# A change to a kernel

A Trainium2 kernel in raw Bass. Each change is traced through the code before it is run; then its result is given, and at the end why.

## The inputs

From the reference program:

~~~python
D_MODEL = 1024
BATCH = 1
SEQ = 256
DEPTH = 2
HEAD_DIM = 64
DIL_PATTERNS = ((128, 1), (512, 4), (2048, 16))
DIL_HEADS_PER_GROUP = 4
DIL_HEADS = len(DIL_PATTERNS) * DIL_HEADS_PER_GROUP
DIL_QBLOCK = 64
NA_HEADS = 8
GRID_W = 64
NA_ROWS_MAX = 8
NA_COLS = 16
NA_QCOLS = 16
D_FF = 2816
ROPE_THETA = 10000.0
RMS_EPS = 1e-6
NEG_INF = -1e30
DIL_QKV = 3 * DIL_HEADS * HEAD_DIM
NA_QKV = 3 * NA_HEADS * HEAD_DIM
IN_WIDTH = DIL_QKV + NA_QKV + 2 * D_MODEL
kernel_name = 'hybrid_dilated_neighbourhood_macaron'
_drawn_inputs = setup_inputs
def setup_inputs(seed: int = 0) -> dict:
    key = jax.random.key(seed)
    ks = jax.random.split(key, 14)
    f32 = jnp.float32
    def normal(k, shape, scale):
        return jax.random.normal(k, shape, f32) * scale
    def gain(k, shape):
        return 1.0 + 0.05 * jax.random.normal(k, shape, f32)
    return {
        'x': normal(ks[0], (BATCH, SEQ, D_MODEL), 1.0),
        'ffn1_norm': gain(ks[1], (DEPTH, D_MODEL)),
        'ffn1_w_up': normal(ks[2], (DEPTH, D_MODEL, 2 * D_FF), D_MODEL ** -0.5),
        'ffn1_w_down': normal(ks[3], (DEPTH, D_FF, D_MODEL), D_FF ** -0.5),
        'mix_norm': gain(ks[4], (DEPTH, D_MODEL)),
        'w_in': normal(ks[5], (DEPTH, D_MODEL, IN_WIDTH), D_MODEL ** -0.5),
        'na_rel_bias': normal(ks[6], (DEPTH, NA_HEADS, 2 * NA_ROWS_MAX - 1, 2 * NA_COLS - 1), 0.1),
        'w_branch_a': normal(ks[7], (DEPTH, DIL_HEADS_PER_GROUP * HEAD_DIM, D_MODEL), (DIL_HEADS_PER_GROUP * HEAD_DIM) ** -0.5),
        'w_branch_b': normal(ks[8], (DEPTH, NA_HEADS * HEAD_DIM, D_MODEL), (NA_HEADS * HEAD_DIM) ** -0.5),
        'w_out': normal(ks[9], (DEPTH, D_MODEL, D_MODEL), D_MODEL ** -0.5),
        'ffn2_norm': gain(ks[10], (DEPTH, D_MODEL)),
        'ffn2_w_up': normal(ks[11], (DEPTH, D_MODEL, 2 * D_FF), D_MODEL ** -0.5),
        'ffn2_w_down': normal(ks[12], (DEPTH, D_FF, D_MODEL), D_FF ** -0.5),
        'final_norm': gain(ks[13], (D_MODEL,)),
    }
def setup_inputs(seed=0):
    import zlib
    import numpy as np
    out = dict(_drawn_inputs(seed))
    spreads = {}
    factors = {'mix_norm': 3.63, 'na_rel_bias': 3.984}
    for name, (base, spread) in spreads.items():
        noise = np.random.default_rng([zlib.crc32(name.encode()), seed]).standard_normal(out[name].shape)
        drawn = base * np.exp(spread * noise) if base else spread * noise
        out[name] = jnp.asarray(drawn.astype(out[name].dtype))
    for name, factor in factors.items():
        out[name] = (out[name] * factor).astype(out[name].dtype)
    return out
~~~

## The kernel

This version passes the check below. Parts that the changes do not touch are left out, as marked.

~~~python
from contextlib import ExitStack
import concourse.bass as bass
import numpy as np
from concourse import mybir
ALU = mybir.AluOpType
ACT = mybir.ActivationFunctionType
F32 = mybir.dt.float32
F32R = mybir.dt.float32r
P = 128
SEQ = 256
TT = SEQ // P
D = 1024
KT = D // P
DEPTH = 2
D_FF = 2816
HD = 64
HALF = HD // 2
# ... lines 18 to 21 left out
NA_HEADS = 8
HEADS = DIL_HEADS + NA_HEADS
GRID_W = 64
NA_COLS = 16
REL_ROWS, REL_COLS = 15, 31
DIL_W = DIL_HEADS * HD
STRIDE = DIL_PATTERNS[1][1]
RUN = SEQ // STRIDE
# ... lines 30 to 35 left out
NB = 512
UNIT = 2048
RING = 3
FC = 256
CHUNKS = D_FF // FC
F_UNITS = 3 * CHUNKS
M_UNITS = 30
L_UNITS = 2 * F_UNITS + M_UNITS
F1_AT, M_AT, F2_AT = 0, F_UNITS, F_UNITS + M_UNITS
assert F_UNITS % RING == 0 and M_UNITS % RING == 0
PHASES = 3
# ... lines 47 to 49 left out
V_AT, VC_AT, NQ_AT, G_AT, BA_AT, BB_AT, O_AT = 6, 8, 9, 15, 23, 24, 26
# ... lines 51 to 57 left out
C_SIN = C_COS + TT * HALF
C_IDENT = C_SIN + TT * HALF
C_ALL = C_IDENT + P
# ... lines 61 to 78 left out
def build(nc, x_in, gains, w_up, w_down, w_in, rel_bias, w_a, w_b, w_out, consts, out):
    bias_rows = nc.dram_tensor("bias_rows", [DEPTH, P, NA_HEADS, BIAS_ROWS, GRID_W], F32, kind="Internal").ap()
    with ExitStack() as ctx:
        def sb(name, shape, dt=F32):
            return ctx.enter_context(nc.sbuf_tensor(name, shape, dt))
        def sem(name):
            return ctx.enter_context(nc.semaphore(name))
        raw = [sb(f"raw{i}", [P, UNIT]) for i in range(RING)]
        w_hi = [sb(f"w_hi{i}", [P, UNIT], F32R) for i in range(RING)]
# ... lines 88 to 93 stand in the diff
        kT = sb("kT", [P, PAIRS, SEQ])
        v = sb("v", [P, TT, HEADS * HD])
        qk_raw = sb("qk_raw", [P, TT, NB])
        gates = sb("gates", [P, TT, 2 * D])
        bias = sb("bias", [P, NA_HEADS, BIAS_ROWS, GRID_W])
        cst = sb("cst", [P, C_ALL])
        hT_hi = sb("hT_hi", [P, 2, SEQ], F32R)
        hT_lo = sb("hT_lo", [P, 2, SEQ], F32R)
# ... lines 102 to 115 left out
        wait_carrier = sb("wait_carrier", [P, 1])
        credits = sb("credits", [P, 2 * RING])
        flat_gates = gates[:, :, :].rearrange("p t n -> p (t n)")
        xg = flat_gates[:, 0:TT * D].rearrange("p (t n) -> p t n", t=TT)
# ... lines 120 to 130 left out
        na_mask = cst[:, C_NAMASK:C_COS]
        cos = cst[:, C_COS:C_SIN].rearrange("p (t d) -> p t d", t=TT)
        sin = cst[:, C_SIN:C_IDENT].rearrange("p (t d) -> p t d", t=TT)
        ident = cst[:, C_IDENT:C_ALL]
        mean_sq4, rstd, half_rstd, half_rstd2, minus_half, eps4 = (stat[:, i, :] for i in range(6))
# ... lines 136 to 142 stand in the diff
        SC = (6, 7)
        PT, OB = 2, 3
        YT = (6, 7, 2)
# ... lines 146 to 162 stand in the diff
        xg_ready = sem("xg_ready")
        xT_done = sem("xT_done")
        xT_hi = sem("xT_hi")
        xT_lo = sem("xT_lo")
        squares_done = sem("squares_done")
# ... lines 168 to 171 left out
        up_done = sem("up_done")
# ... lines 173 to 214 left out
        GROUP4 = ((0, 0), (1, 0), (0, 1), (1, 1))
        GROUP_END = ((0, 0), (0, 1), (1, 0), (1, 1))
        LAST = DEPTH * PHASES
        def groups(ph):
            return GROUP_END if ph == LAST else GROUP4
        def residues(rows):
            return rows.rearrange("(j r) d -> r j d", r=STRIDE)
        def stream_part(tile, r):
            at = r * RUN % P
            return tile[at:at + RUN, r * RUN // P, :]
        def yT_parts(yT, j):
            dst = yT[:, 2 * j:2 * j + 2, :]
            src = bank[YT[j]][:, :].rearrange("p (f s) -> p f s", f=2)
            if j == 0:
                return dst, src
            return dst.rearrange("p f (r j) -> p f r j", r=STRIDE), src.rearrange("p f (j r) -> p f r j", r=STRIDE)
        def keys(h):
            return P if GROUP_HEADS <= h < DIL_HEADS else SEQ
# ... lines 233 to 238 stand in the diff
            def unit(n, slot, parts):
# ... lines 240 to 247 stand in the diff
                    to = place[:, :].rearrange("p (k n) -> p k n", n=2 * FC)
                    for g in range(2):
                        cols = src[:, :, 4 * a:4 * a + 4, g * D_FF:(g + 1) * D_FF]
                        yield to[:, :, g * FC:(g + 1) * FC], cols[l, :, :, bass.ts(c, FC)]
                return parts
            def rows_unit(w, l, k0):
                src = w.rearrange("l (k p) n -> l p k n", p=P)
# ... lines 255 to 264 left out
            def cols_unit(l, c0, a):
                src = w_in.rearrange("l (k p) n -> l p k n", p=P)
                def parts(place):
                    to = place[:, :].rearrange("p (k n) -> p k n", n=NB)
# ... lines 269 to 272 left out
            def qk_unit(l, g, a):
                src = w_in.rearrange("l (k p) n -> l p k n", p=P)
                w = GROUP_HEADS * HD
                def parts(place):
                    to = place[:, :].rearrange("p (k n) -> p k n", n=NB)
                    for j in range(2):
                        c0 = j * DIL_W + g * w
                        yield to[:, :, j * w:(j + 1) * w], src[l, :, 4 * a:4 * a + 4, c0:c0 + w]
                return parts
            def last_v_unit(l):
                src = w_in.rearrange("l (k p) n -> l p k n", p=P)
                c0 = 2 * DIL_W + NB
                def parts(place):
                    to = place[:, :].rearrange("p (k n) -> p k n", n=DIL_W - NB)
# ... lines 287 to 306 stand in the diff
                n0 = l * L_UNITS + M_AT
                m = 0
                for g in range(GROUPS):
                    for a in range(2):
                        unit(n0 + m, m % RING, qk_unit(l, g, a))
                        m += 1
                for a in range(2):
                    unit(n0 + m, m % RING, cols_unit(l, 2 * DIL_W, a))
                    m += 1
                unit(n0 + m, m % RING, last_v_unit(l))
                m += 1
                for i in range(7):
                    for a in range(2):
                        unit(n0 + m, m % RING, cols_unit(l, NA_AT + i * NB, a))
# ... lines 321 to 334 stand in the diff
                sp.dma_start(residues(out)[r, :, :], stream_part(xg, r)).then_inc(out_written, 16)
            sp.wait_ge(out_written, 16 * STRIDE)
        @block.gpsimd
        def _(pool):
            for tile, number in ((minus_half, -0.5), (eps4, 4 * EPS)):
                pool.memset(tile, number).then_inc(numbers_set, 1)
            def norm_factors(ph):
# ... lines 342 to 350 left out
                pool.tensor_tensor(half_rstd2, rstd, half_rstd, ALU.mult).then_inc(rstd_ready, 1)
            pool.wait_ge(numbers_set, 2)
            norm_factors(0)
            for l in range(DEPTH):
                for a in range(2):
                    for r in range(BIAS_ROWS):
# ... lines 357 to 359 left out
                        pool.dma_start(dst, src).then_inc(bias_spread, 16)
            pool.wait_ge(consts_loaded, 16)
            for l in range(DEPTH):
# ... lines 363 to 371 left out
                pool.tensor_tensor(oh, oh, wts, ALU.mult).then_inc(mix_part, 1)
# ... lines 373 to 378 left out
                norm_factors(l * PHASES + 2)
                if l < DEPTH - 1:
                    norm_factors(l * PHASES + 3)
            for t in range(TT):
                pool.wait_ge(end_mean, t + 1)
# ... lines 384 to 395 stand in the diff
                turn = l * (L_UNITS // RING) + (at + u) // RING + 1
# ... lines 397 to 432 stand in the diff
            def feed_forward(l, f, at):
                ph = l * PHASES + 2 * f
                ff = l * 2 + f
                if ph > 0:
                    input_begin(ph)
                input_end(l, ph, at)
                def tanh(c):
                    for t in range(TT):
                        if t == 0:
                            act.wait_ge(up_done, ff * CHUNKS + c + 1)
                        else:
                            unit_used(act, l, at, *((1, None) if isinstance(c, int) and c == 0 else (0, c)))
                        act.activation(tanh_g[:, t, :], bank[UP[t]][:, 0:FC], ACT.Tanh,
                                       scale=half_rstd[:, t:t + 1]).then_inc(tanh_done, 1)
                def hT_upper(c):
                    for t in range(TT):
                        toks = slice(t * P, (t + 1) * P)
                        act.wait_ge(hT_done, ff * 2 * CHUNKS + c * 2 + t + 1)
                        act.activation(hT_hi[:, :, toks], bank[HT[t]][:, 0:2 * P].rearrange("p (k s) -> p k s", k=2),
                                       ACT.Copy).then_inc(hT_hi_done, 1)
                act.wait_ge(rstd_ready, ph + 1)
                tanh(0)
                with act.Fori(1, CHUNKS) as c:
                    hi(l, at, 0, c)
                    hi(l, at, 1, c)
                    hT_upper(c - 1)
                    hi(l, at, 2, c)
                    tanh(c)
                next_hi(l, f, at, 0)
                hT_upper(CHUNKS - 1)
                next_hi(l, f, at, 1)
            def mixer(l):
# ... lines 465 to 467 left out
                for m in range(M_UNITS):
# ... lines 469 to 507 left out
                    for j, i in enumerate(QK_CHUNKS):
                        if m == chunk_steps(i)[-1] + 2:
                            act.wait_ge(qkT_done, l * 5 + j + 1)
                            for s in range(2):
# ... lines 512 to 521 left out
                                act.activation(dst, ft, ACT.Copy, scale=HD ** -0.5 if is_q else 1.0).then_inc(qkT_read, 1)
# ... lines 523 to 525 left out
                    if m == Y_AT:
                        for j in range(3):
                            act.wait_ge(yT_done, l * 3 + j + 1)
                            dst, src = yT_parts(yT_hi, j)
                            act.activation(dst, src, ACT.Copy).then_inc(yT_hi_done, 1)
                    if m == O_AT - 1:
                        for g, (t, n) in enumerate(GROUP4):
                            act.wait_ge(mT_done, l * 4 + g + 1)
# ... lines 534 to 550 stand in the diff
                feed_forward(l, 1, F2_AT)
            for g in range(4):
                sum_squares(LAST, g)
            for t in range(TT):
                act.wait_ge(result_ready, t + 1)
                r = t * P // RUN + 1
                act.dma_start(residues(out)[r, :, :], stream_part(xg, r)).then_inc(out_written, 16)
            act.wait_ge(out_written, 16 * STRIDE)
        @block.vector
        def _(dve):
            for i in range(2 * RING):
                dve.memset(credits[:, i:i + 1], 0.0).then_inc((lo_done, split_free)[i % 2], 1)
            def lo(l, at, u, c=None):
                slot = (at + u) % RING
                n = l * L_UNITS + at + u
                if c is not None:
                    n = n + c * 3
                dve.wait_ge(hi_done, n + 1)
                dve.tensor_tensor(w_lo[slot][:, :], raw[slot][:, :], w_hi[slot][:, :].bitcast(F32),
# ... lines 570 to 620 stand in the diff
            def feed_forward(l, f, at):
                ph = l * PHASES + 2 * f
                ff = l * 2 + f
                if ph > 0:
                    input_groups(l, ph, at)
                input_end(l, ph, at)
                dve.wait_ge(rstd_ready, ph + 1)
                def hide(c):
                    for t in range(TT):
                        k = ff * 2 * CHUNKS + c * 2 + t + 1
                        dve.wait_ge(tanh_done, k)
                        dve.scalar_tensor_tensor(gated[:, t, :], tanh_g[:, t, :], 1.0, bank[UP[t]][:, 0:FC],
                                                 ALU.add, ALU.mult).then_inc(gated_done, 1)
                        dve.wait_ge(gated_done, k)
                        dve.scalar_tensor_tensor(hidden[:, t, :], gated[:, t, :], half_rstd2[:, t:t + 1],
                                                 bank[UP[t]][:, FC:2 * FC], ALU.mult, ALU.mult).then_inc(hidden_done, 1)
                def hT_lower(c):
                    for t in range(TT):
                        toks = slice(t * P, (t + 1) * P)
                        dve.wait_ge(hT_hi_done, ff * 2 * CHUNKS + c * 2 + t + 1)
                        dve.tensor_tensor(hT_lo[:, :, toks], bank[HT[t]][:, 0:2 * P].rearrange("p (k s) -> p k s", k=2),
                                          hT_hi[:, :, toks].bitcast(F32), ALU.subtract).then_inc(hT_lo_done, 1)
                hide(0)
                with dve.Fori(1, CHUNKS) as c:
                    lo(l, at, 0, c)
                    lo(l, at, 1, c)
                    hT_lower(c - 1)
                    lo(l, at, 2, c)
                    hide(c)
                next_lo(l, f, at)
                hT_lower(CHUNKS - 1)
# ... lines 652 to 744 left out
            def mixer(l):
# ... lines 746 to 749 left out
                for m in range(M_UNITS):
# ... lines 751 to 772 left out
                    if m == Y_AT:
                        for j in range(3):
                            dve.wait_ge(yT_hi_done, l * 3 + j + 1)
                            dst, src = yT_parts(yT_lo, j)
                            upper, _ = yT_parts(yT_hi, j)
                            dve.tensor_tensor(dst, src, upper.bitcast(F32), ALU.subtract).then_inc(yT_lo_done, 1)
                    if m == BA_AT:
                        dve.wait_ge(gates_done, l * 8 + 8)
                        for g, (t, n) in enumerate(GROUP4):
# ... lines 782 to 785 left out
                            dve.scalar_tensor_tensor(merged[:, t, n * NB:(n + 1) * NB], gates[:, t, n * NB:(n + 1) * NB], 1.0,
                                                     bank[BANK_A[t][n]][:, :], ALU.add, ALU.mult).then_inc(a_read, 1)
            def merged_lo(l, g):
                t, n = GROUP4[g]
                dve.wait_ge(mT_hi, l * 4 + g + 1)
                dve.tensor_tensor(a_lo[:, 4 * n:4 * n + 4, t * P:(t + 1) * P],
# ... lines 792 to 813 stand in the diff
                feed_forward(l, 1, F2_AT)
            end_groups(DEPTH - 1)
        @block.tensor
        def _(pe):
            def product(dst, s_hi, s_lo, m_hi, m_lo, start, stop):
# ... lines 819 to 821 left out
            def split_ready(l, at, u, c=None):
                n = l * L_UNITS + at + u
                if c is not None:
                    n = n + c * 3
                pe.wait_ge(lo_done, n + 1 + RING)
            def cols(slot, t, a, dst, start, stop, js=range(4), nk=4):
                w = UNIT // nk
                for j in js:
                    k = nk * a + j
                    mm = product(dst[:, 0:w], a_hi[:, k, t * P:(t + 1) * P], a_lo[:, k, t * P:(t + 1) * P],
                                 w_hi[slot][:, j * w:(j + 1) * w], w_lo[slot][:, j * w:(j + 1) * w],
                                 start and j == 0, stop and j == nk - 1)
                return mm
            def rows(slot, s_hi, s_lo, k0, t, n, dst, start, stop):
                for j in range(2):
                    at = j * D + n * NB
                    mm = product(dst[:, :], s_hi[:, k0 + j, t * P:(t + 1) * P], s_lo[:, k0 + j, t * P:(t + 1) * P],
                                 w_hi[slot][:, at:at + NB], w_lo[slot][:, at:at + NB], start and j == 0, stop and j == 1)
# ... lines 840 to 854 stand in the diff
                        pe.wait_ge(xT_lo, ph * 4 + 2 * a + t + 1)
# ... lines 856 to 861 stand in the diff
                def up(c, a, t, slot):
                    mm = cols(slot, t, a, bank[UP[t]], a == 0, a == 1)
                    if t == 1:
                        mm.then_inc(split_free, 1)
                    elif a == 1:
                        mm.then_inc(up_done, 1)
                def turn(c, t):
                    pe.wait_ge(hidden_done, ff * 2 * CHUNKS + c * 2 + t + 1)
                    for j in range(2):
                        tr = pe.transpose(bank[HT[t]][:, j * P:(j + 1) * P], hidden[:, t, j * P:(j + 1) * P], ident)
                    tr.then_inc(hT_done, 1)
                def down(c, slot, start, stop, between=None):
# ... lines 874 to 887 stand in the diff
                        pe.wait_ge(hidden_done, ff * 2 * CHUNKS + (c - 1) * 2 + t + 1)
                        up(c, 0, t, 2)
                    for t in range(TT):
                        turn(c - 1, t)
                    split_ready(l, at, 0, c)
# ... lines 893 to 909 stand in the diff
                    src = qk_rot
                else:
                    pe.wait_ge(proj_read, l * 16 + 2 * i + 2)
                    src = qk_raw
                for f in range(4):
                    for t in range(TT):
                        at = (f % 2) * SEQ + t * P
                        tr = pe.transpose(bank[PROJ[i % 2][f // 2]][:, at:at + P], src[:, t, f * P:(f + 1) * P], ident)
                tr.then_inc(qkT_done, 1)
            def scores(l, p):
                for t in range(TT):
                    for hh in range(2):
# ... lines 922 to 924 left out
                        mm = pe.matmul(bank[SC[hh]][:, t * SEQ:t * SEQ + keys(h)], qT[rows_, p, t * P:(t + 1) * P],
                                       kT[rows_, p, k0:k0 + keys(h)], start=True, stop=True)
                        if t == TT - 1:
                            mm.then_inc(scores_done, 1)
            def turn_probs(l, h):
# ... lines 930 to 936 left out
                tr.then_inc(probsT_done, 1)
# ... lines 938 to 951 left out
            def mixer(l):
# ... lines 953 to 969 left out
                for m in range(2, O_AT):
# ... lines 971 to 990 left out
                    if i is not None:
# ... lines 992 to 1001 left out
                        for t in range(TT):
# ... lines 1003 to 1006 left out
                            for q in range(2):
                                js = range(q * nk // 2, (q + 1) * nk // 2)
                                mm = cols(slot, t, a, bank[PROJ[i % 2][t]], a == 0, last, js, nk)
                                if q == 1 and t == 1:
                                    mm.then_inc(split_free, 1)
                                elif q == 1 and last:
                                    mm.then_inc(proj_done, 1)
# ... lines 1014 to 1020 left out
                    elif m == BA_AT:
# ... lines 1022 to 1024 left out
                        for g, (t, n) in enumerate(GROUP4):
                            mm = rows(slot, yT_hi, yT_lo, 0, t, n, bank[BANK_A[t][n]], True, True)
                            mm.then_inc(a_done if g < 3 else split_free, 1)
                    else:
# ... lines 1029 to 1031 left out
                        last = m == BB_AT + 1
                        for g, (t, n) in enumerate(GROUP4):
                            if last and g == 3:
                                merged_transposes(0)
                            mm = rows(slot, yT_hi, yT_lo, 2 * (m - BB_AT) + 2, t, n, bank[BANK_B[t][n]], not last, last)
                            if g == 3:
                                mm.then_inc(split_free, 1)
                            elif last:
                                mm.then_inc(b_done, 1)
                merged_transposes(1)
                for j in range(4):
                    m = O_AT + j
                    split_ready(l, M_AT, m)
                    if j == 2:
                        pe.wait_ge(mT_lo, l * 4 + 4)
# ... lines 1047 to 1054 stand in the diff
                        elif j == 3:
                            mm.then_inc(acc_done, 1)
                    if j == 0:
# ... lines 1058 to 1063 stand in the diff
                mixer(l)
                feed_forward(l, 1, F2_AT)
_INS = ["ffn1_w_up", "ffn1_w_down", "ffn2_w_up", "ffn2_w_down", "w_in", "na_rel_bias", "w_branch_a", "w_branch_b", "w_out"]
def _constants():
    pos = np.arange(SEQ).reshape(RUN, STRIDE).T.reshape(-1)
    rel = pos[None, :] - pos[:, None]
    parts = []
    for g, (window, dilation) in enumerate(DIL_PATTERNS):
        half = window // 2 // dilation
# ... lines 1073 to 1087 left out
    parts.append(np.eye(P, dtype=np.float32))
# ... lines 1089 to 1104 left out
~~~

## The check

Each version is built for the chip and then run in the instruction-level simulator with its race detector on. The run must end, and the outputs must be finite and agree with the reference within bounds. A version can fail by a data race, a semaphore race, a deadlock, NaN or inf, wrong values, a read of memory that it has not written, or a refusal by the build. The simulator fills memory that was never written with NaN and refuses most reads of bytes that still belong to an earlier tile. The race detector takes semaphore waits and drains, with what follows from them, as order. Queue order serves between TensorE's matmuls and transposes, except in the row-tile case below; on another engine it does not order a compute instruction's write after an earlier compute instruction's read, whatever the distance. It also counts as data races, when nothing orders them, two engines on one PSUM bank and 32-partition quadrant, reads included; two matmuls from different row tiles of one tiling mode into one bank and quadrant; and two Pool instructions in which different Q7 cores both read or both write the same 16 partitions, the cores being counted from each operand's start partition. A wait on an engine's compute instruction covers its earlier compute instructions. Most reads of SBUF or PSUM bytes last written under another tensor's name are refused, padding included.

## Change 1, to the kernel above

~~~diff
--- before.py
+++ after.py
@@ -88,6 +88,8 @@
         w_lo = [sb(f"w_lo{i}", [P, UNIT], F32R) for i in range(RING)]
         x = sb("x", [P, TT, D])
         gain = sb("gain", [P, D])
+        gain_rows = sb("gain_rows", [P, P])
+        gainT = sb("gainT", [P, DEPTH * PHASES * KT])
         a_hi = sb("a_hi", [P, KT, SEQ], F32R)
         a_lo = sb("a_lo", [P, KT, SEQ], F32R)
         qT = sb("qT", [P, PAIRS, SEQ])
@@ -136,7 +138,7 @@
         half_sums = stat[:, 6:8, :]
         bank = [ctx.enter_context(nc.psum_tensor(f"bank{i}", [P, NB], F32)) for i in range(8)]
         UP = (0, 1)
-        TR = (2, 3)
+        TR = (2, 3, 4, 6)
         HT = (2, 3)
         ACC = ((4, 5), (6, 7))
         PROJ = ((0, 1), (4, 5))
@@ -146,17 +148,21 @@
         BANK_A = ((0, 1), (6, 7))
         BANK_B = ((4, 2), (5, 3))
         MT = (0, 1)
-        x_loaded = [sem(f"x_loaded{t}") for t in range(TT)]
+        x_loaded = [sem(f"x_loaded{g}") for g in range(4)]
         ident_loaded = sem("ident_loaded")
         consts_loaded = sem("consts_loaded")
-        first_gain = sem("first_gain")
         gain_loaded = sem("gain_loaded")
+        gain_rows_loaded = sem("gain_rows_loaded")
+        gain_turned = sem("gain_turned")
+        gainT_ready = sem("gainT_ready")
         bias_spread = sem("bias_spread")
         bias_loaded = sem("bias_loaded")
         bias_ready = sem("bias_ready")
         raw_arrived = [sem(f"raw_arrived{i}") for i in range(RING)]
         hi_done = sem("hi_done")
-        first_half = sem("first_half")
+        part_arrived = [sem(f"part_arrived{h}") for h in range(4)]
+        part_hi = sem("part_hi")
+        part_lo = sem("part_lo")
         lo_done = sem("lo_done")
         split_free = sem("split_free")
         x_updated = sem("x_updated")
@@ -233,6 +239,17 @@
         def unit_used(eng, l, at, u, c=None):
             n = l * L_UNITS + at + u + 1 + RING
             eng.wait_ge(split_free, n if c is None else n + c * 3)
+        def load_x(eng, g):
+            t, n = GROUP4[g]
+            runs = x[:, t, n * NB:(n + 1) * NB]
+            for i in range(P // RUN):
+                r = t * (P // RUN) + i
+                eng.dma_start(runs[i * RUN:(i + 1) * RUN, :], residues(x_in)[r, :, n * NB:(n + 1) * NB]).then_inc(x_loaded[g], 16)
+        def x_ready(eng, ph, g):
+            if ph == 0:
+                eng.wait_ge(x_loaded[g], 16 * P // RUN)
+            else:
+                eng.wait_ge(x_updated, (ph - 1) * 4 + g + 1)
         block = ctx.enter_context(nc.Block())
         @block.sync
         def _(sp):
@@ -240,8 +257,6 @@
                 sp.wait_ge(lo_done, n + 1)
                 for dst, src in parts(raw[slot]):
                     sp.dma_start(dst, src).then_inc(raw_arrived[slot], 16)
-            def load_gain(row):
-                sp.dma_start(gain[:, :], gains[row, :].partition_broadcast(P)).then_inc(gain_loaded, 16)
             def up_unit(f, l, c, a):
                 src = w_up[f].rearrange("l (k p) n -> l p k n", p=P)
                 def parts(place):
@@ -287,20 +302,32 @@
                     for j in range(2):
                         yield to[:, 4 * j:4 * j + 4, :], src[l, :, 4 * j:4 * j + 4, c0:NA_AT]
                 return parts
-            def feed_forward(f, l, at, next_gain):
+            def first_part(a, h):
+                src = w_up[0].rearrange("l (k p) n -> l p k n", p=P)
+                to = raw[a][:, :].rearrange("p (k n) -> p k n", n=2 * FC)
+                for g in range(2):
+                    k = 4 * a + 2 * h
+                    sp.dma_start(to[:, 2 * h:2 * h + 2, g * FC:(g + 1) * FC],
+                                 src[0, :, k:k + 2, g * D_FF:g * D_FF + FC]).then_inc(part_arrived[2 * a + h], 16)
+            def feed_forward(f, l, at):
                 n0 = l * L_UNITS + at
-                unit(n0, 0, up_unit(f, l, 0, 0))
-                unit(n0 + 1, 1, up_unit(f, l, 0, 1))
+                if n0 > 0:
+                    unit(n0, 0, up_unit(f, l, 0, 0))
+                    unit(n0 + 1, 1, up_unit(f, l, 0, 1))
                 with sp.Fori(1, CHUNKS) as c:
                     unit(n0 + c * 3 - 1, 2, up_unit(f, l, c, 0))
                     unit(n0 + c * 3, 0, up_unit(f, l, c, 1))
                     unit(n0 + c * 3 + 1, 1, down_unit(f, l, c - 1))
-                load_gain(next_gain)
                 unit(n0 + F_UNITS - 1, 2, down_unit(f, l, CHUNKS - 1))
-            sp.dma_start(gain[:, 0:NB], gains[0, 0:NB].partition_broadcast(P)).then_inc(first_gain, 16)
-            sp.dma_start(ident, consts[:, C_IDENT:C_ALL]).then_inc(ident_loaded, 16)
+            load_x(sp, 0)
+            first_part(0, 0)
+            load_x(sp, 2)
+            first_part(0, 1)
+            load_x(sp, 3)
+            first_part(1, 0)
+            first_part(1, 1)
             for l in range(DEPTH):
-                feed_forward(0, l, F1_AT, l * PHASES + 1)
+                feed_forward(0, l, F1_AT)
                 sp.wait_ge(bias_spread, 16 * DEPTH * 2 * BIAS_ROWS)
                 sp.dma_start(bias[:, :, :, :].rearrange("p h r k -> p (h r k)"),
                              bias_rows.rearrange("l p h r k -> l p (h r k)")[l, :, :]).then_inc(bias_loaded, 16)
@@ -321,14 +348,15 @@
                         m += 1
                 unit(n0 + m, m % RING, rows_unit(w_a, l, 0))
                 m += 1
-                load_gain(l * PHASES + 2)
+                if l == DEPTH - 1:
+                    sp.dma_start(gain[:, :], gains[LAST, :].partition_broadcast(P)).then_inc(gain_loaded, 16)
                 for k0 in (0, 2):
                     unit(n0 + m, m % RING, rows_unit(w_b, l, k0))
                     m += 1
                 for k0 in range(0, KT, 2):
                     unit(n0 + m, m % RING, rows_unit(w_out, l, k0))
                     m += 1
-                feed_forward(1, l, F2_AT, l * PHASES + 3)
+                feed_forward(1, l, F2_AT)
             for t in range(TT):
                 sp.wait_ge(result_ready, t + 1)
                 r = t * P // RUN
@@ -384,12 +412,10 @@
                 pool.tensor_tensor(rstd[:, t:t + 1], mean_sq4[:, t:t + 1], minus_half[:, t:t + 1], ALU.pow).then_inc(rstd_ready, 1)
         @block.scalar
         def _(act):
-            def load_x(t):
-                for r in range(t * P // RUN, (t + 1) * P // RUN):
-                    act.dma_start(stream_part(x, r), residues(x_in)[r, :, :]).then_inc(x_loaded[t], 16)
-            for t in range(TT):
-                load_x(t)
-            act.dma_start(gain[:, NB:D], gains[0, NB:D].partition_broadcast(P)).then_inc(gain_loaded, 16)
+            act.dma_start(ident, consts[:, C_IDENT:C_ALL]).then_inc(ident_loaded, 16)
+            act.dma_start(gain_rows[0:DEPTH * PHASES * KT, :],
+                          gains[0:LAST, :].rearrange("g (k p) -> (g k) p", p=P)).then_inc(gain_rows_loaded, 16)
+            load_x(act, 1)
             def hi(l, at, u, c=None):
                 slot = (at + u) % RING
                 n = l * L_UNITS + at + u
@@ -397,36 +423,36 @@
                 if c is not None:
                     n = n + c * 3
                     turn = turn + c
-                act.wait_ge(raw_arrived[slot], turn * 32)
+                act.wait_ge(raw_arrived[slot], (turn if slot == 2 else turn - 1) * 32)
                 act.wait_ge(split_free, n + 1)
                 act.activation(w_hi[slot][:, :], raw[slot][:, :], ACT.Copy).then_inc(hi_done, 1)
             def transposed_hi(ph, g):
                 t, n = GROUP4[g]
                 act.wait_ge(xT_done, ph * 4 + g + 1)
-                act.activation(a_hi[:, 4 * n:4 * n + 4, t * P:(t + 1) * P],
-                               bank[TR[g % 2]][:, :].rearrange("p (k s) -> p k s", k=4), ACT.Copy).then_inc(xT_hi, 1)
+                for j in range(4):
+                    k = 4 * n + j
+                    upper = act.activation(a_hi[:, k, t * P:(t + 1) * P], bank[TR[g]][:, j * P:(j + 1) * P], ACT.Copy,
+                                           scale=gainT[:, ph * KT + k:ph * KT + k + 1])
+                upper.then_inc(xT_hi, 1)
             def sum_squares(ph, g):
                 t, n = groups(ph)[g]
-                if ph == LAST:
-                    act.wait_ge(x_updated, (ph - 1) * 4 + g + 1)
-                else:
-                    act.wait_ge(xg_ready, ph * 4 + g + 1)
+                x_ready(act, ph, g)
                 if g >= 2:
                     act.wait_ge(squares_done, ph * 4 + g - 1)
                 act.activation(squares[:, g % 2 * NB:(g % 2 + 1) * NB], x[:, t, n * NB:(n + 1) * NB], ACT.Square,
                                scale=(1 if ph == LAST else 2) * D ** -0.5,
                                accum_out=half_sums[:, n, t:t + 1]).then_inc(squares_done, 1)
             def input_begin(ph):
-                sum_squares(ph, 0)
                 transposed_hi(ph, 0)
-                sum_squares(ph, 1)
-                sum_squares(ph, 2)
                 transposed_hi(ph, 1)
+                for g in range(3):
+                    sum_squares(ph, g)
             def input_end(l, ph, at):
                 hi(l, at, 2)
-                sum_squares(ph, 3)
-                transposed_hi(ph, 2)
-                transposed_hi(ph, 3)
+                if ph > 0:
+                    sum_squares(ph, 3)
+                    transposed_hi(ph, 2)
+                    transposed_hi(ph, 3)
             def next_hi(l, f, at, u):
                 if f == 0 or l < DEPTH - 1:
                     hi(l, at, F_UNITS + u)
@@ -534,17 +560,22 @@
                             act.activation(a_hi[:, 4 * n:4 * n + 4, t * P:(t + 1) * P],
                                            bank[MT[g % 2]][:, :].rearrange("p (k s) -> p k s", k=4),
                                            ACT.Copy).then_inc(mT_hi, 1)
+            def first_hi(a, h):
+                act.wait_ge(part_arrived[2 * a + h], 32)
+                half = act.activation(w_hi[a][:, h * D:(h + 1) * D], raw[a][:, h * D:(h + 1) * D], ACT.Copy)
+                half.then_inc(part_hi if h == 0 else hi_done, 1)
+            act.wait_ge(gainT_ready, 1)
             transposed_hi(0, 0)
-            act.wait_ge(raw_arrived[0], 32)
-            act.activation(w_hi[0][:, 0:D], raw[0][:, 0:D], ACT.Copy).then_inc(first_half, 1)
-            act.activation(w_hi[0][:, D:UNIT], raw[0][:, D:UNIT], ACT.Copy).then_inc(hi_done, 1)
+            first_hi(0, 0)
             transposed_hi(0, 1)
+            first_hi(0, 1)
+            transposed_hi(0, 2)
+            transposed_hi(0, 3)
+            first_hi(1, 0)
+            first_hi(1, 1)
+            for g in range(4):
+                sum_squares(0, g)
             act.dma_start(cst[:, 0:C_IDENT], consts[:, 0:C_IDENT]).then_inc(consts_loaded, 16)
-            hi(0, F1_AT, 1)
-            for t in range(TT):
-                act.wait_ge(x_loaded[t], 16 * P // RUN)
-                sum_squares(0, t)
-            sum_squares(0, 2)
             for l in range(DEPTH):
                 feed_forward(l, 0, F1_AT)
                 mixer(l)
@@ -570,51 +601,53 @@
                                   ALU.subtract).then_inc(lo_done, 1)
             def update(l, ph, end, g):
                 t, n = groups(ph)[g]
-                k = (ph - 1) * 4 + g + 1
                 if g < 3:
                     dve.wait_ge(acc_done, (ph - 1) * 3 + g + 1)
                 else:
                     unit_used(dve, l, end, -1)
                 part = x[:, t, n * NB:(n + 1) * NB]
                 dve.scalar_tensor_tensor(part, bank[ACC[t][n]][:, :], 0.5, part, ALU.mult, ALU.add).then_inc(x_updated, 1)
-                return k
-            def scaled(ph, g, updated=None):
-                t, n = groups(ph)[g]
-                if updated is not None:
-                    dve.wait_ge(x_updated, updated)
+            def scaled(g):
+                t, n = groups(LAST)[g]
+                dve.wait_ge(x_updated, (LAST - 1) * 4 + g + 1)
                 dve.tensor_tensor(xg[:, t, n * NB:(n + 1) * NB], x[:, t, n * NB:(n + 1) * NB],
                                   gain[:, n * NB:(n + 1) * NB], ALU.mult).then_inc(xg_ready, 1)
             def transposed_lo(ph, g):
                 t, n = GROUP4[g]
                 dve.wait_ge(xT_hi, ph * 4 + g + 1)
-                dve.tensor_tensor(a_lo[:, 4 * n:4 * n + 4, t * P:(t + 1) * P],
-                                  bank[TR[g % 2]][:, :].rearrange("p (k s) -> p k s", k=4),
-                                  a_hi[:, 4 * n:4 * n + 4, t * P:(t + 1) * P].bitcast(F32),
-                                  ALU.subtract).then_inc(xT_lo, 1)
+                for j in range(4):
+                    k = 4 * n + j
+                    lower = dve.scalar_tensor_tensor(a_lo[:, k, t * P:(t + 1) * P], bank[TR[g]][:, j * P:(j + 1) * P],
+                                                     gainT[:, ph * KT + k:ph * KT + k + 1],
+                                                     a_hi[:, k, t * P:(t + 1) * P].bitcast(F32), ALU.mult, ALU.subtract)
+                lower.then_inc(xT_lo, 1)
             def input_groups(l, ph, at):
-                dve.wait_ge(gain_loaded, ph * 16 + 16)
-                for g in range(3):
-                    scaled(ph, g, update(l, ph, at, g))
+                update(l, ph, at, 0)
+                update(l, ph, at, 1)
                 transposed_lo(ph, 0)
-                scaled(ph, 3, update(l, ph, at, 3))
+                update(l, ph, at, 2)
                 transposed_lo(ph, 1)
+                update(l, ph, at, 3)
                 lo(l, at, 1)
             def end_groups(l):
-                dve.wait_ge(gain_loaded, LAST * 16 + 16)
+                dve.wait_ge(gain_loaded, 16)
                 for t in range(TT):
                     for n in range(2):
                         g = 2 * t + n
-                        scaled(LAST, g, update(l, LAST, L_UNITS, g))
+                        update(l, LAST, L_UNITS, g)
+                        scaled(g)
                     dve.wait_ge(squares_done, LAST * 4 + 2 * t + 2)
                     dve.scalar_tensor_tensor(mean_sq4[:, t:t + 1], half_sums[:, 0, t:t + 1], EPS, half_sums[:, 1, t:t + 1],
                                              ALU.add, ALU.add).then_inc(end_mean, 1)
                     dve.wait_ge(rstd_ready, LAST + t + 1)
-                    dve.wait_ge(xg_ready, LAST * 4 + 2 * t + 2)
+                    dve.wait_ge(xg_ready, 2 * t + 2)
                     dve.tensor_scalar(xg[:, t, :], xg[:, t, :], rstd[:, t:t + 1], None, ALU.mult).then_inc(result_ready, 1)
             def input_end(l, ph, at):
-                transposed_lo(ph, 2)
+                if ph > 0:
+                    transposed_lo(ph, 2)
                 lo(l, at, 2)
-                transposed_lo(ph, 3)
+                if ph > 0:
+                    transposed_lo(ph, 3)
             def next_lo(l, f, at):
                 if f == 0 or l < DEPTH - 1:
                     lo(l, at, F_UNITS)
@@ -792,22 +825,25 @@
                                   bank[MT[g % 2]][:, :].rearrange("p (k s) -> p k s", k=4),
                                   a_hi[:, 4 * n:4 * n + 4, t * P:(t + 1) * P].bitcast(F32),
                                   ALU.subtract).then_inc(mT_lo, 1)
-            dve.wait_ge(first_gain, 16)
-            dve.wait_ge(x_loaded[0], 16 * P // RUN)
-            scaled(0, 0)
+            def first_lo(a, h):
+                part = slice(h * D, (h + 1) * D)
+                if h == 0:
+                    dve.wait_ge(part_hi, a + 1)
+                else:
+                    dve.wait_ge(hi_done, a + 1)
+                half = dve.tensor_tensor(w_lo[a][:, part], raw[a][:, part], w_hi[a][:, part].bitcast(F32), ALU.subtract)
+                half.then_inc(part_lo if h == 0 else lo_done, 1)
+            dve.wait_ge(gain_turned, 1)
+            dve.tensor_copy(gainT[:, :], bank[5][:, 0:LAST * KT]).then_inc(gainT_ready, 1)
+            dve.wait_ge(gainT_ready, 1)
             transposed_lo(0, 0)
-            dve.wait_ge(x_loaded[1], 16 * P // RUN)
-            scaled(0, 1)
-            dve.wait_ge(first_half, 1)
-            dve.tensor_tensor(w_lo[0][:, 0:D], raw[0][:, 0:D], w_hi[0][:, 0:D].bitcast(F32), ALU.subtract)
-            dve.wait_ge(hi_done, 1)
-            dve.tensor_tensor(w_lo[0][:, D:UNIT], raw[0][:, D:UNIT], w_hi[0][:, D:UNIT].bitcast(F32),
-                              ALU.subtract).then_inc(lo_done, 1)
+            first_lo(0, 0)
             transposed_lo(0, 1)
-            dve.wait_ge(gain_loaded, 16)
-            scaled(0, 2)
-            scaled(0, 3)
-            lo(0, F1_AT, 1)
+            first_lo(0, 1)
+            transposed_lo(0, 2)
+            transposed_lo(0, 3)
+            first_lo(1, 0)
+            first_lo(1, 1)
             for l in range(DEPTH):
                 feed_forward(l, 0, F1_AT)
                 mixer(l)
@@ -840,15 +876,12 @@
                 return mm
             def input_transposes(ph, g):
                 t, n = GROUP4[g]
-                pe.wait_ge(xg_ready, ph * 4 + g + 1)
-                if g >= 2:
-                    pe.wait_ge(xT_lo, ph * 4 + g - 1)
+                x_ready(pe, ph, g)
                 for j in range(4):
                     c = n * NB + j * P
-                    tr = pe.transpose(bank[TR[g % 2]][:, j * P:(j + 1) * P], xg[:, t, c:c + P], ident)
+                    tr = pe.transpose(bank[TR[g]][:, j * P:(j + 1) * P], x[:, t, c:c + P], ident)
                 tr.then_inc(xT_done, 1)
             def input_products(l, ph, at, part):
-                input_transposes(ph, 1)
                 for a in range(2):
                     split_ready(l, at, a)
                     for t in range(TT):
@@ -856,6 +889,23 @@
                         part(a, t)
                         if a == 0:
                             input_transposes(ph, t + 2)
+            def first_products():
+                for g in range(1, 4):
+                    input_transposes(0, g)
+                for a in range(2):
+                    for h in range(2):
+                        if h == 0:
+                            pe.wait_ge(part_lo, a + 1)
+                        else:
+                            split_ready(0, F1_AT, a)
+                        for t in range(TT):
+                            pe.wait_ge(xT_lo, 2 * a + t + 1)
+                            mm = cols(a, t, a, bank[UP[t]], a == 0, a == 1, (2 * h, 2 * h + 1))
+                            if h == 1:
+                                if t == 1:
+                                    mm.then_inc(split_free, 1)
+                                elif a == 1:
+                                    mm.then_inc(up_done, 1)
             def feed_forward(l, f, at):
                 ph = l * PHASES + 2 * f
                 ff = l * 2 + f
@@ -874,14 +924,17 @@
                     for g, (t, n) in enumerate(groups(ph + 1) if stop else GROUP4):
                         if n == 0:
                             pe.wait_ge(hT_lo_done, ff * 2 * CHUNKS + c * 2 + t + 1)
-                        if g == 3 and between is not None:
-                            between()
+                        if g >= 2 and between is not None:
+                            between(g - 2)
                         mm = rows(slot, hT_hi, hT_lo, 0, t, n, bank[ACC[t][n]], start, stop)
                         if g == 3:
                             mm.then_inc(split_free, 1)
                         elif stop:
                             mm.then_inc(acc_done, 1)
-                input_products(l, ph, at, lambda a, t: up(0, a, t, a))
+                if ph == 0:
+                    first_products()
+                else:
+                    input_products(l, ph, at, lambda a, t: up(0, a, t, a))
                 def chunk(c, first, last):
                     split_ready(l, at, -1, c)
                     for t in range(TT):
@@ -893,17 +946,17 @@
                     for t in range(TT):
                         up(c, 1, t, 0)
                     split_ready(l, at, 1, c)
-                    down(c - 1, 1, first, False, (lambda: turn(c, 0)) if last else None)
+                    down(c - 1, 1, first, False, (lambda i: turn(c, 0) if i == 1 else None) if last else None)
                 chunk(1, True, False)
                 with pe.Fori(2, CHUNKS - 1) as c:
                     chunk(c, False, False)
                 chunk(CHUNKS - 1, False, True)
                 turn(CHUNKS - 1, 1)
                 split_ready(l, at, F_UNITS - 1)
-                down(CHUNKS - 1, 2, False, True, lambda: next_transposes(l, f, ph + 1))
-            def next_transposes(l, f, ph):
-                if f == 0 or l < DEPTH - 1:
-                    input_transposes(ph, 0)
+                down(CHUNKS - 1, 2, False, True, lambda i: next_transposes(ph + 1, i))
+            def next_transposes(ph, g):
+                if ph < LAST:
+                    input_transposes(ph, g)
             def qk_transposes(l, j, i):
                 if i < GROUPS:
                     pe.wait_ge(rope_done, (l * GROUPS + i + 1) * 2)
@@ -1047,8 +1100,8 @@
                     for g, (t, n) in enumerate(GROUP4):
                         if j == 0 and n == 0:
                             pe.wait_ge(mT_lo, l * 4 + t + 1)
-                        if j == 3 and g == 3:
-                            input_transposes(ph + 1, 0)
+                        if j == 3 and g >= 2:
+                            input_transposes(ph + 1, g - 2)
                         mm = rows((M_AT + m) % RING, a_hi, a_lo, 2 * j, t, n, bank[ACC[t][n]], j == 0, j == 3)
                         if g == 3:
                             mm.then_inc(split_free, 1)
@@ -1058,6 +1111,8 @@
                         merged_transposes(2)
                         merged_transposes(3)
             pe.wait_ge(ident_loaded, 16)
+            pe.wait_ge(gain_rows_loaded, 16)
+            pe.transpose(bank[5][:, 0:LAST * KT], gain_rows[0:LAST * KT, :], ident[0:LAST * KT, 0:LAST * KT]).then_inc(gain_turned, 1)
             input_transposes(0, 0)
             for l in range(DEPTH):
                 feed_forward(l, 0, F1_AT)
~~~

### Trace

1. The hunks, in order.
- New SBUF tensors: `gain_rows` [128,128] and `gainT` [128,48].
- `TR` becomes banks 2, 3, 4, 6.
- Semaphores: `x_loaded` ×4, `part_arrived` ×4, `part_hi`, `part_lo`, three gain semaphores; `first_gain` and `first_half` go.
- `load_x` loads x per group; `x_ready` waits on `x_loaded` or `x_updated`.
- `load_gain` goes.
- SP: units 0 and 1 arrive in halves through `first_part`.
- SP: `gain` is loaded once, row `LAST`.
- ACT: loads `ident`, `gain_rows` and x group 1.
- ACT: `raw_arrived` target lowered for slots 0 and 1; `transposed_hi` scales by `gainT`; squares wait on `x_ready`.
- ACT prologue: `first_hi`.
- DVE: `scaled` only at the end; `transposed_lo` multiplies by `gainT`; `input_groups` reordered.
- DVE prologue: bank 5 copied to `gainT`; `first_lo`.
- PE: transposes read `x`; the `xT_lo` wait for g ≥ 2 goes.
- PE: `first_products`.
- PE: `between` runs at g = 2 and 3 of `down`; `next_transposes` takes g.
- PE mixer: two input transposes at j = 3.
- PE prologue: gain transpose into bank 5.

2. Loads of x. Four `out_written` increments over two tiles fit `STRIDE` = 4, `RUN` = 64. `load_x` issues two DMAs, total 32, and `16 * P // RUN` = 32, so each wait needs both. SP loads groups 0, 2, 3 and ACT loads group 1. Group 3 = (1,1) covers residues 2, 3 and columns 512:1024. All of x is written.

3. The gain path. 48 rows of 128 land in `gain_rows[0:48]`, and only those rows are read, after `gain_rows_loaded` 16. The transpose writes `bank[5][:, 0:48]`; DVE reads that range after `gain_turned`. Column `ph*8+k` holds gain element `k*128+p` on partition p, which is the feature on partition p of transposed block k. ACT and DVE both wait `gainT_ready` 1. Bank 5 is next written by `down`, after PE waits on `xT_lo`, a later DVE instruction. A [128,1] pointer scale is a listed ACTIVATE operand in the Trainium skill, "ScalarE: Activation LUTs". The `scalar_tensor_tensor` has one PSUM input, and its SBUF inputs start at partition 0. hi = round(x·g) and lo = x·g − hi keep the split.

4. Ring counts. Units 0 and 1 no longer increment `raw_arrived`. Unit 3, slot 0: `hi(0,0,0,c=1)` has turn 2 and waits 32, its first arrival. Unit 2, slot 2: turn 1, 32. The last unit, 191, slot 2: turn 32+31+1 = 64, the 64th arrival. Unit 189, slot 0: turn 64, waits 63·32, the 63rd arrival. `hi_done` reaches 1 and 2 from `first_hi(a,1)`; `lo(…,2)` waits 3. `lo_done` is 3 credits, then 4 and 5. Can unit 3 overwrite `raw[0]` early? It waits `lo_done` 4, from `first_lo(0,1)`, which covers `first_lo(0,0)` and followed `hi_done` 1. All readers of `raw[0]` are done.

5. `first_products`. `first_part(a,h)` fills k-slots 2h, 2h+1, elements h·1024 onward, which `cols` reads for `js=(2h,2h+1)` with w = 512. h = 0 waits `part_lo` a+1; h = 1 waits `lo_done` a+4. `start` is set only at a = 0, j = 0, once in bank 0 and once in bank 1. The Trainium skill, "PSUM — Partial Sum Buffer", warns of two open groups in one bank; these sit in different banks. `split_free` goes to 4 and 5 and `up_done` to 1; `tanh(0)` for t = 1 waits 0+1+1+3 = 5. PE's `split_free` increments follow its waits on DVE instructions later than the credits.

6. A cycle in the prologue? PE does all four transposes on load semaphores alone. ACT needs `gainT_ready`, `xT_done` and `part_arrived`. DVE needs `xT_hi` 1–4 and the hi counts, in the order ACT gives them. The four squares of phase 0 follow, then `hi(…,2)`, then `rstd_ready` 1. `input_end` skips groups 2 and 3 for ph = 0 on both engines, so `xT_hi` and `xT_lo` stand at 4.

7. Banks 4 and 6 are also `ACC[0][0]` and `ACC[1][0]`. Does the removed `xT_lo` wait leave them open? For ph = 1, transpose 2 into bank 4 waits `x_updated` 3; update 0 read bank 4 and is covered. Transpose 3 into bank 6 waits 4, covering update 1. For ph = 5 the values are 19 and 20. ACT reads the bank in four instructions, and DVE starts after `xT_hi` on the last. The next PE writes to 4 and 6 follow `pe.wait_ge(xT_lo, ph * 4 + 2 * a + t + 1)` at a = 1. The mixer's call of `input_products` is left out.

8. Banks 2 and 3, now written at g = 2 and 3 of the last `down`. They are `HT`. With `GROUP4`, g = 0 and g = 1 have n = 0 and wait `hT_lo_done` for both t, so both banks are drained. In the mixer they are in `BANK_B`; PE passed `mT_lo` l·4+4 at j = 2, a DVE instruction downstream of the merge, whose lines are left out. In the last chunk `turn(c, 0)` still runs at g = 3 only.

9. A cycle at the phase edge? At g = 2 PE waits update 0, which needs `acc_done` from g = 0; at g = 3 it waits update 1, which needs g = 1. DVE then runs `transposed_lo(ph,0)`, update 2 (g = 2 done), `transposed_lo(ph,1)`, update 3 (`split_free` of g = 3), `lo(…,1)`. ACT gives `xT_hi` 1 and 2 before any square. `hi(…,2)` needs the g = 3 credit, which depends on nothing later. For ph+1 = `LAST` the transposes are skipped.

10. Overwrites. `transposed_hi(ph,0)` and `(ph,1)` write `a_hi` k 0–3, while j = 3 reads k 6, 7; the earlier reads are covered by `xT_done`, since a wait on a PE instruction covers earlier ones. `a_lo` follows through `xT_hi`. PE now reads `x`; the next update of that part waits `acc_done` or `split_free` from later matmuls. ACT's reads of `x` precede `tanh_done` or `yT_hi_done`, which DVE waits on before the next update. Squares g = 2, 3 keep their `squares_done` wait. The definition of `squares` is left out.

11. The end. `xg_ready` has four increments and waits 2 and 4. `gain` has one write, awaited at 16 before `scaled`. `scaled(g)` waits `x_updated` 21–24, as do the last squares. SBUF grows by 704 bytes per partition; the total cannot be formed.

12. No fault follows from the printed lines. The riskiest new access is the transpose into bank 4 or 6 just after the accumulator there is read, closed by `eng.wait_ge(x_updated, (ph - 1) * 4 + g + 1)` in `x_ready`. Remaining risk lies in SBUF space, the 48-row transpose and the omitted mixer lines. The version is expected to pass.

Verdict before the run: it passes the check (chance of passing: 80 in 100).

### Result

The version passed the check. It also gave the right result on a Trainium2 chip.

## Why change 1 passed

A near version failed with a data race:

~~~text
PsumBankConflict: PSUM bank conflict (core 0): DVE READ(bank2) and the earlier Activation READ(bank2) both use PSUM bank 2, partitions 0-31, and nothing orders them: the earlier instruction is Activation instruction #8 and engine DVE is only synchronized with Activation instructions through #5.
Prior Instruction I-635 : ACT Activation out=[dt.float32r@a_hi_set+768:[[2048, 128], [1, 128]]] in=[dt.float32@bank2_set+384:[[512, 128], [1, 128]], 0, dt.float32@gainT_set+3:[[48, 128], [1, 1]], 0] func=ActivationFunctionType.Copy  update:S[xT_hi]++1
[cut]
~~~

From that version to this one (the hunks that bear on the fault; 8 others are left out):

~~~diff
--- before.py
+++ after.py
@@ -432,6 +432,7 @@
                 for j in range(4):
                     k = 4 * n + j
-                    act.activation(a_hi[:, k, t * P:(t + 1) * P], bank[TR[g]][:, j * P:(j + 1) * P], ACT.Copy,
-                                   scale=gainT[:, ph * KT + k:ph * KT + k + 1]).then_inc(xT_hi, 1)
+                    upper = act.activation(a_hi[:, k, t * P:(t + 1) * P], bank[TR[g]][:, j * P:(j + 1) * P], ACT.Copy,
+                                           scale=gainT[:, ph * KT + k:ph * KT + k + 1])
+                upper.then_inc(xT_hi, 1)
             def sum_squares(ph, g):
                 t, n = groups(ph)[g]
@@ -615,17 +615,18 @@
             def transposed_lo(ph, g):
                 t, n = GROUP4[g]
+                dve.wait_ge(xT_hi, ph * 4 + g + 1)
                 for j in range(4):
                     k = 4 * n + j
-                    dve.wait_ge(xT_hi, (ph * 4 + g) * 4 + j + 1)
-                    dve.scalar_tensor_tensor(a_lo[:, k, t * P:(t + 1) * P], bank[TR[g]][:, j * P:(j + 1) * P],
-                                             gainT[:, ph * KT + k:ph * KT + k + 1],
-                                             a_hi[:, k, t * P:(t + 1) * P].bitcast(F32),
-                                             ALU.mult, ALU.subtract).then_inc(xT_lo, 1)
+                    lower = dve.scalar_tensor_tensor(a_lo[:, k, t * P:(t + 1) * P], bank[TR[g]][:, j * P:(j + 1) * P],
+                                                     gainT[:, ph * KT + k:ph * KT + k + 1],
+                                                     a_hi[:, k, t * P:(t + 1) * P].bitcast(F32), ALU.mult, ALU.subtract)
+                lower.then_inc(xT_lo, 1)
             def input_groups(l, ph, at):
-                for g in range(3):
-                    update(l, ph, at, g)
+                update(l, ph, at, 0)
+                update(l, ph, at, 1)
                 transposed_lo(ph, 0)
+                update(l, ph, at, 2)
+                transposed_lo(ph, 1)
                 update(l, ph, at, 3)
-                transposed_lo(ph, 1)
                 lo(l, at, 1)
             def end_groups(l):
~~~

The change turns one read of the transpose bank into four per engine. In `transposed_hi` ACT reads `bank[TR[g]]` in four activations, and in `transposed_lo` DVE reads the same bank in four instructions. The version holds because `upper.then_inc(xT_hi, 1)` sits on the last activation alone and `dve.wait_ge(xT_hi, ph * 4 + g + 1)` stands before the DVE loop. A wait on an engine's compute instruction covers its earlier compute instructions, so ACT has left the bank before DVE enters.

The near version incremented `xT_hi` per slice and waited `dve.wait_ge(xT_hi, (ph * 4 + g) * 4 + j + 1)`. For ph = 0, g = 0, j = 0 that is 1: DVE could read columns 0:128 of bank 2 while ACT still read later slices. The message names I-635, the j = 3 activation (`bank2_set+384`, `gainT_set+3`, `a_hi_set+768`), ACT's #8, with DVE synchronized only through #5, three instructions earlier. The DVE instruction is cut; it is likely the j = 0 one.

The rule comes from the check and the message: two engines on one bank and quadrant must be ordered, reads included. The Trainium skill, "PSUM — Partial Sum Buffer", agrees: a ScalarE read against a VectorE read collides even on disjoint columns. The near version on a chip: not run.

The trace in hindsight. Step 7 decided it: "ACT reads the bank in four instructions, and DVE starts after `xT_hi` on the last." It gave that one sentence and did not state the bank rule; step 12 ranked the transposes into banks 4 and 6 as riskier, whereas the near version broke on the ACT/DVE hand-over of bank 2. Steps 2, 7, 8 and 10 leaned on left-out lines: `STRIDE` = 4 was inferred, and the mixer's call of `input_products`, the merge and `squares` are not printed. The pass settles the SBUF space, the 48-row transpose and those mixer orderings; the chip run also gave the right result.

To carry over. When one engine's read of a PSUM bank is split into several instructions and another engine reads that bank next, check that the second engine's first read waits on the last of them. A per-slice wait orders addresses, but the conflict is per bank and quadrant.
